# A change to a kernel

A Trainium2 kernel in Tile. Each change is traced through the code before it is run; then its result is given, and at the end why.

## The inputs

From the reference program:

~~~python
D_MODEL = 1024
BATCH = 1
SEQ = 512
DEPTH = 1
HEAD_DIM = 128
HEADS_PER_GROUP = 4
DILATED_GROUPS = ((128, 1), (512, 4), (2048, 16))
N_GROUPS = 3
N_ATTN_HEADS = N_GROUPS * HEADS_PER_GROUP
ATTN_QKV_WIDTH = N_ATTN_HEADS * HEAD_DIM
ATTN_OUT_WIDTH = HEADS_PER_GROUP * HEAD_DIM
BAND_BLOCK = 128
LRU_WIDTH = D_MODEL
LRU_HEADS = 4
LRU_HEAD_DIM = LRU_WIDTH // LRU_HEADS
CONV_WIDTH = 4
LRU_C = 8.0
D_FF = 2816
REL_BUCKETS = 32
REL_MAX_DISTANCE = 2048
NORM_EPS = 1e-6
N_BRANCHES = 2
W_IN_COLS = 3 * ATTN_QKV_WIDTH + 2 * LRU_WIDTH + N_BRANCHES * D_MODEL
kernel_name = "hybrid_dilated_attn_rglru_macaron"
_drawn_inputs = setup_inputs
def setup_inputs(seed: int = 0) -> dict:
    key = jax.random.key(seed)
    ks = jax.random.split(key, 32)
    f32 = jnp.float32
    def w(k, shape, fan_in):
        return jax.random.normal(k, shape, f32) * (fan_in ** -0.5)
    def gain(k):
        return 1.0 + 0.05 * jax.random.normal(k, (DEPTH, D_MODEL), f32)
    a0 = jax.random.uniform(ks[20], (DEPTH, LRU_WIDTH), f32, 0.9, 0.999)
    s = a0 ** (1.0 / LRU_C)
    a_param = jnp.log(s) - jnp.log1p(-s)
    return {
        "x": jax.random.normal(ks[0], (BATCH, SEQ, D_MODEL), f32),
        "ffn1_norm_pre": gain(ks[1]),
        "ffn1_norm_post": gain(ks[2]),
        "ffn1_w_gate": w(ks[3], (DEPTH, D_MODEL, D_FF), D_MODEL),
        "ffn1_w_up": w(ks[4], (DEPTH, D_MODEL, D_FF), D_MODEL),
        "ffn1_w_down": w(ks[5], (DEPTH, D_FF, D_MODEL), D_FF),
        "mix_norm_pre": gain(ks[6]),
        "mix_norm_post": gain(ks[7]),
        "w_in": w(ks[8], (DEPTH, D_MODEL, W_IN_COLS), D_MODEL),
        "rel_bias_table": 0.2 * jax.random.normal(ks[9], (REL_BUCKETS, N_ATTN_HEADS), f32),
        "conv_w": w(ks[10], (DEPTH, CONV_WIDTH, LRU_WIDTH), CONV_WIDTH),
        "conv_b": 0.02 * jax.random.normal(ks[11], (DEPTH, LRU_WIDTH), f32),
        "lru_w_x": w(ks[12], (DEPTH, LRU_HEADS, LRU_HEAD_DIM, LRU_HEAD_DIM), LRU_HEAD_DIM),
        "lru_b_x": 0.02 * jax.random.normal(ks[13], (DEPTH, LRU_HEADS, LRU_HEAD_DIM), f32),
        "lru_w_a": w(ks[14], (DEPTH, LRU_HEADS, LRU_HEAD_DIM, LRU_HEAD_DIM), LRU_HEAD_DIM),
        "lru_b_a": 0.02 * jax.random.normal(ks[15], (DEPTH, LRU_HEADS, LRU_HEAD_DIM), f32),
        "lru_a_param": a_param,
        "w_attn_branch": w(ks[16], (DEPTH, ATTN_OUT_WIDTH, D_MODEL), ATTN_OUT_WIDTH),
        "w_rec_branch": w(ks[17], (DEPTH, LRU_WIDTH, D_MODEL), LRU_WIDTH),
        "w_out": w(ks[18], (DEPTH, D_MODEL, D_MODEL), D_MODEL),
        "ffn2_norm_pre": gain(ks[21]),
        "ffn2_norm_post": gain(ks[22]),
        "ffn2_w_gate": w(ks[23], (DEPTH, D_MODEL, D_FF), D_MODEL),
        "ffn2_w_up": w(ks[24], (DEPTH, D_MODEL, D_FF), D_MODEL),
        "ffn2_w_down": w(ks[25], (DEPTH, D_FF, D_MODEL), D_FF),
    }
def setup_inputs(seed=0):
    import zlib
    import numpy as np
    out = dict(_drawn_inputs(seed))
    spreads = {}
    factors = {'lru_b_x': 8.0, 'lru_b_a': 8.0, 'ffn2_norm_post': 3.566}
    for name, (base, spread) in spreads.items():
        noise = np.random.default_rng([zlib.crc32(name.encode()), seed]).standard_normal(out[name].shape)
        drawn = base * np.exp(spread * noise) if base else spread * noise
        out[name] = __import__('jax').numpy.asarray(drawn.astype(out[name].dtype))
    for name, factor in factors.items():
        out[name] = (out[name] * factor).astype(out[name].dtype)
    return out
~~~

## The kernel

This version passes the check below. Parts that the changes do not touch are left out, as marked.

~~~python
import math
from contextlib import ExitStack
import numpy as np
import concourse.bass as bass
import concourse.tile as tile
from concourse import mybir
from concourse._compat import with_exitstack
F32 = mybir.dt.float32
F32R = mybir.dt.float32r
AF = mybir.ActivationFunctionType
ALU = mybir.AluOpType
AX = mybir.AxisListType
P = 128
T = 512
D = 1024
KC = D // P
NF = 22
FF_PARTS = ((0, 4), (4, 8), (8, 12), (12, 16), (16, 22))
# ... lines 19 to 23 left out
HB = 256
# ... lines 25 to 27 left out
AHEAD = 100
EVAC = 200
NFIRST = 5
WARM = 10
VALUES = (0, 1, 2)
QKB = 6
CB = 6
GATE1 = ((), (0, 1), (2, 3, 4), (5, 6, 7))
# ... lines 36 to 41 stand in the diff
    order = [("std", f) for f in range(NSTD[n])]
    after = {FF_PARTS[a + 1][0] + i: (a, i) for a in SEVEN[n] for i in range(len(SEVEN_STEPS))}
    if 0 not in SEVEN[n]:
        order += [("down", 0, 0), ("down", 0, 1)]
    ready = False
    for f in range(NSTD[n], NF):
        if not ready:
            order.append(("prep", f))
        if f in after:
            order.append(("prepd",) + after[f])
        ready = f + 1 < NF
        if ready:
            order.append(("prep", f + 1))
        if f in after:
            order.append(("seeds",) + after[f])
        order.append(("prod", f))
        if f in after:
            order.append(("down7",) + after[f])
# ... lines 60 to 65 stand in the diff
        for kk in range(part_blocks(a)):
            plan.append((("down", n, a, half, kk), 1024))
    def ffn(n):
        for ev in ffn_order(n):
            if ev[0] == "std":
                plan.append((("gate", n, ev[1]), 1024))
                plan.append((("up", n, ev[1]), 1024))
            elif ev[0] == "prep":
                plan.append((("gu", n, ev[1]), 2048))
            elif ev[0] == "down":
                down(n, *ev[1:])
            elif ev[0] == "prepd":
                for q in SEVEN_RAW[ev[2]]:
                    plan.append((("dq", n, ev[1], q), 1024))
        for half in range(2):
            down(n, len(FF_PARTS) - 1, half)
    def values(g):
        for k in range(4):
            plan.append((("v", g, k), 1024))
    def qk(h):
        for g in range(NG):
            plan.append((("pair", g * 4 + h, 12 + g * 4 + h), 2048))
    ffn(1)
    del plan[:4]
    for k in range(KC):
        plan.insert(k, (("start", k), 512))
    for g in VALUES:
        values(g)
    for h in range(NH):
        qk(h)
    for c in range(0, KC, 2):
        plan.append((("pair", 52 + c, 53 + c), 2048))
    for m in range(KC):
        plan.append((("attn", m), 512))
# ... lines 100 to 110 stand in the diff
        for kk in range(4):
            plan.append((("out", half, kk), 1024))
    ffn(2)
    return plan
def stream_groups():
    groups, cur, w = [], [], 0
    for key, width in stream_plan():
        if w + width > RAW_W or (cur and cur[0][0][0] == "start"):
            groups.append(cur)
            cur, w = [], 0
        cur.append((key, w, width))
        w += width
    groups.append(cur)
# ... lines 124 to 132 left out
def hybrid_layer(ctx: ExitStack, tc: tile.TileContext, xT: bass.AP, xN: bass.AP, wst: bass.AP,
                 first: bass.AP, rows: bass.AP, consts: bass.AP, bias: bass.AP, out: bass.AP):
    nc = tc.nc
    DVE, ACT, PE = nc.vector, nc.scalar, nc.tensor
    cpool = ctx.enter_context(tc.tile_pool(name="cpool", bufs=1))
    bpool = ctx.enter_context(tc.tile_pool(name="bpool", bufs=6))
    wpool = ctx.enter_context(tc.tile_pool(name="wpool", bufs=4))
    tpool = ctx.enter_context(tc.tile_pool(name="tpool", bufs=4))
    npool = ctx.enter_context(tc.tile_pool(name="npool", bufs=1))
    psum = ctx.enter_context(tc.tile_pool(name="psum", bufs=1, space=bass.MemoryType.PSUM))
    dpool = ctx.enter_context(tc.tile_pool(name="dpool", bufs=1, space=bass.MemoryType.DRAM))
# ... lines 144 to 148 left out
    facc = cpool.tile([P, KC, T], F32, name="facc")
    hs = {}
    def new_h():
        hs["t"] = [bpool.tile([P, 4, T], F32, name="h", tag="b") for _ in range(2)]
    def hm(m, sl=slice(0, T)):
        return hs["t"][m // 4][:, m % 4, sl]
    def hb(b, sl=slice(0, D)):
        return hs["t"][b // 2].rearrange("p k t -> p (k t)")[:, b % 2 * D:b % 2 * D + D][:, sl]
# ... lines 157 to 162 left out
    same = cst[:, P:2 * P]
# ... lines 164 to 167 left out
    state = {"g": 0, "i": 0, "off": 0, "raw": None, "ahead": AHEAD}
    def raw_of(key):
        g, i = state["g"], state["i"]
        grp = groups[g]
        if i == 0:
            w = grp[-1][1] + grp[-1][2]
            raw = wpool.tile([P, RAW_W], F32, name="raw", tag="raw", bufs=2)
            src = bass.AP(tensor=wst.tensor, offset=wst.offset + state["off"], ap=[[w, P], [1, w]])
# ... lines 176 to 180 left out
        src = state["raw"][:, o:o + w]
# ... lines 182 to 186 left out
    def fetch(key, slot=None, ahead=0):
        with tc.high_priority(offset=ahead if slot else state["ahead"]):
            src = raw_of(key)
            w = src.shape[-1]
            t = slot() if slot else w8() if w > 512 else w4()
            split(t[:, 0, :w], t[:, 1, :w], src)
            return t[:, 0, :w], t[:, 1, :w]
    def w8():
        return wpool.tile([P, 2, 1024], F32R, name="w8", tag="w8", bufs=4)
    def w4():
        return wpool.tile([P, 2, 512], F32R, name="w4", tag="w4", bufs=2)
    def big(shape, dt=F32R):
        return bpool.tile(shape, dt, name="big", tag="b")
    def fetch_start():
        raws = [wpool.tile([P, RAW_W], F32, name="raw", tag="raw", bufs=2) for _ in range(2)]
# ... lines 202 to 222 left out
    def acc_ps():
        return psum.tile([P, T], F32, name="acc", tag="acc", bufs=5)
    def aux_ps():
        return psum.tile([P, T], F32, name="aux", tag="aux", bufs=3)
# ... lines 227 to 229 left out
        PE.matmul(ps, wh, xh, start=first, stop=False)
        PE.matmul(ps, wh, xl, start=False, stop=False)
        PE.matmul(ps, wl, xh, start=False, stop=last)
    class Act:
        def __init__(self, hi, lo):
            self.hi, self.lo, self.n = hi, lo, len(hi)
# ... lines 236 to 238 left out
    def gemm(ps, wt, x, sl=slice(0, T), ks=None):
        n = x.n
        a, b = k128(wt[0], n), k128(wt[1], n)
        for k in ks or range(n):
            mm3(ps, a[:, k, :], b[:, k, :], x.hi[k][:, sl], x.lo[k][:, sl], k == 0, k == n - 1)
# ... lines 244 to 256 left out
    HALVES = (slice(0, HB), slice(HB, T))
# ... lines 258 to 270 left out
        DVE.scalar_tensor_tensor(v, tot, more, y, op0=ALU.add, op1=ALU.mult)
# ... lines 272 to 291 left out
        with tc.high_priority(offset=EVAC):
# ... lines 293 to 300 left out
        ACT.activation(q, src, AF.Square, accum_out=t)
        return t
    def tokens(ps, ws, x, b, fill=lambda: None, ks=None):
# ... lines 304 to 322 left out
    def last_product(key, nk, x, added, grow, slots, block, fills={}, apart=False):
        sums = {}
        warm(eps)
        for half, fs in enumerate(FHALVES):
# ... lines 327 to 330 left out
            for b in range(4):
# ... lines 332 to 336 left out
                src, y = ps, fb(b, fs)
                if added:
                    DVE.tensor_add(y, ps, y)
                    src = y
# ... lines 341 to 345 left out
    class Boundary:
# ... lines 347 to 349 left out
        def block(self, b, sums):
# ... lines 351 to 353 left out
            r = root([square(hb(b, fs)) for fs in FHALVES], 1.0)
            us = []
            for fs in FHALVES:
                u = tmp("u")
                DVE.scalar_tensor_tensor(u, hb(b, fs), r, self.grow[:, fs], op0=ALU.mult, op1=ALU.mult)
                us.append(u)
            self.u[b] = us
        def turn(self, b):
            for i, u in enumerate(self.u.pop(b)):
# ... lines 363 to 365 left out
                src = ps.rearrange("p (k t) -> p k t", k=4)
                hi, lo = (t[:, :, b * P:(b + 1) * P] for t in (self.his[i], self.los[i]))
                ACT.activation(hi, src, AF.Copy)
                DVE.tensor_sub(lo, src, hi.bitcast(F32))
                ACT.activation(fb(b, FHALVES[i]), ps, AF.Copy)
    def act_of(his, los):
        return Act([his[k // 4][:, k % 4, :] for k in range(8)], [los[k // 4][:, k % 4, :] for k in range(8)])
    def x_forms(gname, r, pool):
        spool[0] = pool
# ... lines 375 to 377 left out
        def form(name, src, tile_=None):
            v = tile_ if tile_ is not None else big([P, 2, 4, HB])
            t[name] = v[:, 0], v[:, 1]
            split(v[:, 0], v[:, 1], src)
# ... lines 382 to 384 left out
        def sum2():
            d[2] = pool.tile([P, 4, HB], F32, name="t2", tag="s", bufs=2)
            DVE.scalar_tensor_tensor(d[2], x11, -1.0, d[1], op0=ALU.mult, op1=ALU.subtract)
        def scaled():
            for m in range(KC):
                DVE.scalar_tensor_tensor(hm(m), hm(m), col(gname, m), r, op0=ALU.mult, op1=ALU.mult)
# ... lines 391 to 399 left out
        def third():
            form("p6", d[2], tx_slot(pool))
            DVE.scalar_tensor_tensor(d[2], d[2], -1.0, x10, op0=ALU.mult, op1=ALU.subtract)
            form("p3", x11)
        def fourth():
            form("p4", d[2])
# ... lines 406 to 419 stand in the diff
            t[name] = tuple(z[i][:, :, HALVES[j]] for z in (his, los))
        def copies():
            for name in ("p1", "p2", "p3"):
                v = big([P, 2, 4, HB])
                for i in range(2):
                    nc.gpsimd.dma_start(v[:, i], t[name][i])
                t[name] = v[:, 0], v[:, 1]
        def form(name, v, src):
            t[name] = tuple(v[:, i].rearrange("p b (k t) -> p k b t", k=4) for i in range(2))
            split(v[:, 0], v[:, 1], src)
        def early():
            if copied:
                copies()
            d[1], d[2] = (pool.tile([P, 2, T], F32, name="ts", tag="s", bufs=2) for _ in range(2))
            DVE.tensor_sub(d[1], quarter(0, 0), x01)
            DVE.scalar_tensor_tensor(d[2], x11, -1.0, d[1], op0=ALU.mult, op1=ALU.subtract)
            DVE.tensor_sub(x01, x11, x01)
        def middle():
            form("p6", slot(), d[2])
            DVE.scalar_tensor_tensor(d[2], d[2], -1.0, x10, op0=ALU.mult, op1=ALU.subtract)
            form("p5", big([P, 2, 2, T]), d[1])
        def late():
            form("p7", big([P, 2, 2, T]), x01)
# ... lines 443 to 453 stand in the diff
            a, b, c, d = w8(), w8(), w8(), w4()
            split(a[:, 0, :], a[:, 1, :], raw[:, 1024:2048])
            DVE.tensor_add(g1, s12[:, 0, :], g1)
            split(b[:, 0, :], b[:, 1, :], s12.rearrange("p s c -> p (s c)"))
            split(c[:, 0, :], c[:, 1, :], raw[:, 0:1024])
            split(d[:, 0, :], d[:, 1, :], g1)
            lo, hi = slice(0, 512), slice(512, 1024)
            return {"p1": a[:, :, lo], "p2": a[:, :, hi], "p6": b[:, :, lo], "p5": b[:, :, hi],
                    "p7": c[:, :, lo], "p4": c[:, :, hi], "p3": d}
    def seventh(t, w, p, ps, start):
        if len(t[p][0].shape) == 4:
            ps = ps.rearrange("q (b t) -> q b t", b=2)
        for k in range(4):
            ks = slice(k * P, (k + 1) * P)
            wh, wl, xh, xl = w[p][:, 0, ks], w[p][:, 1, ks], t[p][0][:, k], t[p][1][:, k]
# ... lines 469 to 486 stand in the diff
        c5 = copy(z)
# ... lines 488 to 502 stand in the diff
            seventh(t, w, p, ps, start)
        def copy(ps):
            c = tpool.tile([P, HB], F32, name="c", tag="c", bufs=CB)
            with tc.high_priority(offset=EVAC):
                ACT.activation(c, ps, AF.Copy)
            return c
        def sum_of(dst, ps, c):
            with tc.high_priority(offset=EVAC):
                DVE.tensor_add(dst, seen(ps), seen(c))
# ... lines 512 to 514 left out
        sum_of(g[0], y, c1)
        product("p6", b, False)
        c6 = copy(b)
        product("p5", z, True)
        c5 = copy(z)
        product("p7", b, False)
        c7 = copy(b)
        sum_of(u[1], c7, c5)
        product("p4", y, True)
        sum_of(u[0], y, c7)
        product("p3", z, False)
        sum_of(g[1], z, c6)
    def ffn(n, x, r, forms_x, apool, pss):
        t, steps = forms_x
        acts, sevens = {}, {}
        def f32r_big():
            return apool.tile([P, 4, T], F32R, name="xf", tag="xf", bufs=4)
        def part_of(f):
            return next(a for a, (f0, f1) in enumerate(FF_PARTS) if f < f1)
        def act_at(f):
            a = part_of(f)
            i = f - FF_PARTS[a][0]
            if a == 0:
                if i == 0:
                    acts[0] = apool.tile([P, 8, T], F32R, name="act", tag="e", bufs=1)
                at = acts[0]
            else:
                if i == 0:
                    acts[a] = apool.tile([P, 4, T], F32R, name="act4", tag="tt", bufs=1)
                elif i % 2 == 0:
# ... lines 545 to 548 left out
        def part(a):
            his, los = zip(*(acts["at", f] for f in range(*FF_PARTS[a])))
            return Act(his, los)
        def into(f, put):
            a = part_of(f)
            if a not in SEVEN[n]:
                u = tmp("u")
                put(u, lambda ap: ap)
                split(*act_at(f), u)
                return
            i = f - FF_PARTS[a][0]
            if i == 0:
                sevens[a] = {"tt": apool.tile([P, 4, 2, HB], F32, name="tt", tag="tt", bufs=1)}
            x = sevens[a]
            tt = x["tt"]
            put(tt[:, i // 2 * 2:i // 2 * 2 + 2, i % 2, :], lambda ap: ap.rearrange("p (q t) -> p q t", q=2))
            q = tt.rearrange("p q j t -> p q (j t)")
            def pair(*ps):
                v = f32r_big().rearrange("p (s c) t -> p s (c t)", s=2)
                for k, p in enumerate(ps):
                    x[p] = v[:, :, k * T:k * T + T]
                return v
            def form(v, src):
                split(v[:, 0], v[:, 1], src)
            if i == (1 if a else 3):
                pair("p1", "p7")
                form(x["p1"], q[:, 0])
                DVE.tensor_sub(q[:, 0], q[:, 0], q[:, 1])
            if i == 3:
                with tc.high_priority(offset=AHEAD):
                    DVE.tensor_sub(q[:, 1], q[:, 3], q[:, 1])
                    form(x["p7"], q[:, 1])
                    two = pair("p6", "p4")
                    v = f32r_big().rearrange("p c t -> p (c t)")
                    x["p5"] = v[:, 0:2 * T].rearrange("p (s t) -> p s t", s=2)
                    form(x["p5"], q[:, 0])
                    DVE.scalar_tensor_tensor(q[:, 0], q[:, 3], -1.0, q[:, 0], op0=ALU.mult, op1=ALU.subtract)
                    DVE.scalar_tensor_tensor(q[:, 1], q[:, 0], -1.0, q[:, 2], op0=ALU.mult, op1=ALU.subtract)
                    form(two, tt[:, 0:2].rearrange("p q j t -> p (q j t)"))
                    form(pair("p2", "p3"), tt[:, 2:4].rearrange("p q j t -> p (q j t)"))
        def std_out(psg, psu, f):
            g = tmp("g")
            if r is None:
                ACT.activation(g, psg, AF.Silu)
                into(f, lambda dst, v: DVE.tensor_mul(dst, v(psu), v(g)))
                return
            u = tmp("u0")
            DVE.tensor_mul(g, psg, r)
            ACT.activation(g, g, AF.Silu)
            DVE.tensor_mul(u, psu, r)
            into(f, lambda dst, v: DVE.tensor_mul(dst, v(u), v(g)))
        def down(a, half):
            ws = [fetch(("down", n, a, half, kk)) for kk in range(part_blocks(a))]
            late = [aux_ps() for _ in range(3)] if half == 0 else []
            if late:
                tokens_late(late, ws, part(a))
            for b in range(4):
                if late:
                    ps = late.pop(0)
                else:
                    ps = aux_ps()
                    tokens(ps, ws, part(a), b)
                ACT.activation(fb(b, FHALVES[half]), ps, AF.Copy)
# ... lines 612 to 623 stand in the diff
            into(f, lambda dst, v: DVE.scalar_tensor_tensor(dst, v(g), -1.0, v(u), op0=ALU.mult, op1=ALU.mult))
        def d_forms(a, i):
            x, w = sevens[a], {}
            def form(name, src):
                w[name] = w8()
                split(w[name][:, 0, :], w[name][:, 1, :], src)
            with tc.high_priority(offset=AHEAD):
                raw = [raw_of(("dq", n, a, q)) for q in SEVEN_RAW[i]]
                if i == 0:
                    x["sum"] = apool.tile([P, 2, D], F32, name="sum", tag="wd", bufs=1)[:, 0, :]
                sd = x["sum"]
                if i == 0:
                    g0, u0 = raw
                    form("p1", g0)
                    DVE.tensor_add(sd, g0, u0)
                    form("p7", sd)
                elif i == 1:
                    u1, = raw
                    form("p4", u1)
                    DVE.tensor_add(sd, sd, u1)
                    form("p6", sd)
                elif i == 2:
                    u0, u1 = raw
                    DVE.tensor_add(u0, u0, u1)
                    form("p5", u0)
                else:
                    g1, = raw
                    form("p2", g1)
                    DVE.tensor_add(sd, sd, g1)
# ... lines 653 to 657 left out
        def quarter(o, half):
            return facc.rearrange("p (b h) t -> p b h t", h=2)[:, o:o + 2, half, :]
        def sum_at(p):
            if p in outs:
                o, half, sign = outs[p]
                return quarter(o, half), sign
            return acts["ea"][:, extra.index(p)], 1.0
# ... lines 665 to 668 left out
        def seed(a, p, k):
            if "ea" not in acts:
                acts["ea"] = apool.tile([P, 4, 2, T], F32, name="ea", tag="e", bufs=1)
            ps = seeded[p, k] = aux_ps()
            if follows(a, p):
                src, sign = sum_at(p)
                ACT.activation(ps, src[:, k], AF.Copy, scale=sign)
        def down7(a, i, w):
            x = sevens[a]
            gs = groups(i)
            for m, (p, k) in enumerate(gs):
# ... lines 680 to 687 left out
                dst, sign = sum_at(p)
# ... lines 689 to 711 left out
        for ev in ffn_order(n):
# ... lines 713 to 730 left out
            elif ev[0] == "down7":
                down7(*ev[1:], forms.pop("d"))
            else:
                prod(ev[1], forms.pop(ev[1]))
        a = len(FF_PARTS) - 1
        return lambda half, kk: ("down", n, a, half, kk), part_blocks(a), part(a)
    def act_two(pool):
        ts = [pool.tile([P, 4, T], F32R, name="xf", tag="xf", bufs=4) for _ in range(4)]
        return ts[:2], ts[2:]
    def spare(pool):
        def of(t):
            return t[:, 0:4, :].rearrange("p (s k) t -> p s (k t)", s=2)
        return {"e": lambda: of(pool.tile([P, 8, T], F32R, name="act", tag="e", bufs=1)),
                "tt": lambda: of(pool.tile([P, 4, T], F32R, name="act", tag="tt", bufs=1)),
                "xf": lambda: of(pool.tile([P, 4, T], F32R, name="xf", tag="xf", bufs=4)),
                "tx": lambda: tx_slot(pool).rearrange("p s k t -> p s (k t)")}
    ff1 = ExitStack()
    ap1 = ff1.enter_context(tc.tile_pool(name="act1", bufs=1))
    new_h()
    u1 = act_of(*act_two(ap1))
    acc = npool.tile([P, T], F32, name="acc", tag="acc", bufs=1)
    warm(eps)
    wu = aux_ps()
    for _ in range(WARM):
        PE.matmul(wu[:, :P], ones, ones, start=True, stop=True)
    wts = fetch_start()
    pss = [acc_ps() for _ in range(4)]
    r1 = npool.tile([P, T], F32, name="r", tag="r", bufs=1)
    for k in range(KC):
        wh, wl, raw = wts[k]
        split(wh, wl, raw)
        pre_norm(u1, "g1a", k, FULL)
        sq_add(acc, lambda s: hm(k, s), FULL, k == 0)
        if k == KC - 1:
            rstd(acc, r1, FULL)
        for j in range(4):
            js = slice(j * P, (j + 1) * P)
            mm3(pss[j], wh[:, js], wl[:, js], u1.hi[k], u1.lo[k], k == 0, k == KC - 1)
    nc.sync.dma_start(cst, consts)
    end1 = ffn(1, u1, r1, x_forms("g1a", r1, ap1), ap1, pss)
    new_h()
    for b in range(4):
        nc.gpsimd.dma_start(hb(b), xN[b])
    grow1, grow2 = gains(ap1, 0, 1)
    um_t = [big([P, 4, T]) for _ in range(4)]
    um = act_of(um_t[:2], um_t[2:])
    kept_m = dpool.tile([4, P, D], F32, name="kept_m")
    bd1 = Boundary(0.5, grow2, um_t[:2], um_t[2:], kept_m)
    def block1(b, sums):
        bd1.block(b, sums)
        if b >= 2:
# ... lines 782 to 787 stand in the diff
        apool = apool_cm.__enter__()
        def nat(ap):
            return ap.rearrange("q (b p r) -> q p b r", b=4, p=4)
        def pbr(ap):
            return ap.rearrange("q (p b r) -> q p b r", p=4, b=4)
        vals = {}
        def values(g, first=False):
            if g:
                vals[g] = apool.tile([P, 4, T], F32, name="vals", tag=f"v{g}")
            else:
                vals[g] = tpl.tile([P, 8, T], F32, name="vals", tag="attn")[:, 0:4, :]
            ws = [fetch(("v", g, k)) for k in range(4)] if first else [None] * 4
            pss = [acc_ps() for _ in range(4)] if g != VALUES[1] else [aux_ps(), aux_ps(), aux_ps(), acc_ps()]
            def part(kk, bs):
                wh, wl = (w.rearrange("p (k c) -> p k c", k=2) for w in ws[kk])
                for b in bs:
                    bl = slice(b * P, (b + 1) * P)
                    for i in range(2):
                        k = 2 * kk + i
                        PE.matmul(pss[b], um.hi[k][:, bl], wh[:, i, :], start=k == 0, stop=False)
                        PE.matmul(pss[b], um.hi[k][:, bl], wl[:, i, :], start=False, stop=False)
                        PE.matmul(pss[b], um.lo[k][:, bl], wh[:, i, :], start=False, stop=k == KC - 1)
# ... lines 810 to 816 left out
            else:
                for kk in range(4):
                    ws[kk] = fetch(("v", g, kk))
                    part(kk, range(4))
                for b in range(4):
                    ACT.activation(vals[g][:, b, :], pss[b], AF.Copy)
            if g == 0:
                nv = apool.tile([P, 4, T], F32, name="vals", tag="vn")
                for b in range(4):
# ... lines 826 to 832 stand in the diff
        steps[0]()
        values(VALUES[1])
        steps[1]()
        values(VALUES[2])
        pairs = [[(g * 4 + hd, 12 + g * 4 + hd) for g in range(NG)] for hd in range(NH)]
        order = [("pair",) + p for ps in pairs for p in ps] + [("pair", 52 + c, 53 + c) for c in range(0, KC, 2)]
        forms = {order[0]: w_forms(order[0])}
        steps[2]()
        def pair_of(key):
            i = order.index(key)
            if i + 1 < len(order):
                forms[order[i + 1]] = w_forms(order[i + 1])
            return forms.pop(key)
        def qk(hd):
            q, k = [], []
            for g in range(NG):
                w = pair_of(("pair",) + pairs[hd][g])
                tq, tk = (apool.tile([P, T], F32, name="qk", tag="qk", bufs=QKB) for _ in range(2))
                if g == 0:
                    seven(t, w, acc_ps()[:, :HB], *([nat(x)[:, 2 * i:2 * i + 2] for i in range(2)] for x in (tq, tk)),
                          seen=lambda ap: ap.rearrange("q (p b r) -> q p b r", p=2, b=4))
                else:
                    seven(t, w, acc_ps()[:, :HB], *([x[:, h] for h in HALVES] for x in (tq, tk)))
                q.append(tq)
                k.append(tk)
            cs = slice(hd * P, (hd + 1) * P)
            return q, k, [vals[g][:, :, cs] for g in range(NG)]
        qkvs = {0: qk(0)}
        scale = -1.0 / math.sqrt(P)
        def attend(hd, heads):
            q, k, vt = heads
            bs = apool.tile([P, 512], F32, name="bs", tag="bs", bufs=1)
            nc.sync.dma_start(bs, bias[hd])
            st = apool.tile([P, 2, NG, 4], F32, name="st", tag="st", bufs=2)
            stn = apool.tile([P, 2, 4], F32, name="stn", tag="stn", bufs=2)
# ... lines 868 to 874 left out
            DVE.scalar_tensor_tensor(p0[0][:, 0:128], sp[0][:, 0:128], scale, bs[:, 128:256],
                                     op0=ALU.mult, op1=ALU.add)
            DVE.scalar_tensor_tensor(p0[0][:, 128:384], sp[0][:, 128:384], scale, bs[:, 0:256],
                                     op0=ALU.mult, op1=ALU.add)
            DVE.scalar_tensor_tensor(p0[1].rearrange("q (b c) -> q b c", b=2),
                                     sp[1].rearrange("q (b c) -> q b c", b=2), scale,
                                     bs[:, None, 0:256].to_broadcast([P, 2, 256]),
                                     op0=ALU.mult, op1=ALU.add)
# ... lines 883 to 920 left out
            e = apool.tile([P, NG, 4], F32, name="e", tag="e", bufs=2)
            DVE.tensor_tensor(e, nm[:, None, :].to_broadcast([P, NG, 4]), st[:, 0], op=ALU.subtract)
            ACT.activation(e, e, AF.Exp)
            d = apool.tile([P, NG, 4], F32, name="d", tag="d", bufs=2)
            DVE.tensor_mul(d, e, st[:, 1])
            tot = apool.tile([P, 4], F32, name="tot", tag="tot", bufs=2)
# ... lines 927 to 930 left out
            w0 = apool.tile([P, 4, 1], F32, name="w0", tag="w0", bufs=2)
# ... lines 932 to 941 left out
            for g in (1, 2):
                pv = pg[g - 1]
                DVE.tensor_mul(pv, pv, e[:, g, :, None].to_broadcast([P, 4, P]))
                pts.append(transposed(3 + g, [pv[:, b, :] for b in range(4)]))
            for b in range(4):
                DVE.tensor_scalar(win[b], win[b], w0[:, b, :], None, op0=ALU.mult)
# ... lines 948 to 955 left out
            for i, (b, j) in enumerate(((0, 0), (1, 0), (1, 1), (2, 1), (2, 2), (3, 2), (3, 3))):
# ... lines 957 to 959 left out
            ACT.activation(attn.hi[hd], om, AF.Copy)
            DVE.tensor_sub(attn.lo[hd], om, attn.hi[hd].bitcast(F32))
        for hd in range(NH):
            attend(hd, qkvs.pop(hd))
            if hd + 1 < NH:
                qkvs[hd + 1] = qk(hd + 1)
        for c in range(0, KC, 2):
            g, u = tmp("g"), tmp("u")
            seven(t, pair_of(("pair", 52 + c, 53 + c)), acc_ps()[:, :HB], [g[:, h] for h in HALVES],
                  [u[:, h] for h in HALVES])
# ... lines 970 to 987 stand in the diff
            return lpool.tile([P, 8], F32, name=name)
        o, w = SMALL["ap"]
        av = sm[:, o:o + w]
        na, ab, ex, zz, z2, po = (s8(n) for n in ("na", "ab", "ex", "zz", "z2", "po"))
        sp4, sp8 = s8("sp4"), s8("sp8")
        DVE.tensor_scalar(na, av, -1.0, None, op0=ALU.mult)
        DVE.tensor_tensor(ab, av, na, op=ALU.min)
        ACT.activation(ex, ab, AF.Exp)
        DVE.tensor_scalar(zz, ex, 2.0, None, op0=ALU.add)
# ... lines 997 to 1003 left out
        DVE.tensor_mul(po, po, zz)
        DVE.tensor_scalar(na, na, 0.0, None, op0=ALU.max)
        DVE.scalar_tensor_tensor(po, po, 2.0, na, op0=ALU.mult, op1=ALU.add)
        DVE.tensor_scalar(sp4, po, 4.0, None, op0=ALU.mult)
        DVE.tensor_scalar(sp8, po, -8.0, None, op0=ALU.mult)
        def ip(ap):
# ... lines 1010 to 1024 stand in the diff
                                                 op0=ALU.mult, op1=ALU.add)
                    split(rec.hi[c], rec.lo[c], xc)
# ... lines 1027 to 1032 stand in the diff
                ge = lpool.tile([P, T], F32, name="ge", tag="ge", bufs=6)
                with tc.high_priority(offset=EVAC):
                    DVE.tensor_copy(ge, ps)
                gels[hd].append(ge)
        def gelus(hds):
            for hd in hds:
                for ge in gels[hd]:
                    ACT.activation(ge, ge, AF.Gelu_apprx_tanh)
        def sigmoids():
            while late:
                c = late.pop(0)
                ACT.activation(sig[:, c, :], sig[:, c, :], AF.Sigmoid)
        def gate1(hd):
            for c in GATE1[hd]:
                ps = acc_ps()
                gemm(ps, fetch(("in", 60 + c)), um)
                with tc.high_priority(offset=EVAC):
                    DVE.tensor_copy(sig[:, c, :], ps)
                late.append(c)
        def gates_of(hd):
            wh, wl = fetch(("lru", hd))
# ... lines 1054 to 1057 left out
            for w, bn in ((1, "ba"), (0, "bx")):
                for j in range(2):
                    ps = aux_ps() if w or not j else acc_ps()
                    for i in range(2):
                        js = slice(j * P, (j + 1) * P)
                        mm3(ps, a_[:, w, i, js], b_[:, w, i, js], rec.hi[2 * hd + i], rec.lo[2 * hd + i],
                            i == 0, i == 1)
                    g = lpool.tile([P, T], F32, name="gt", tag="gt", bufs=6)
                    ACT.activation(g, ps, AF.Sigmoid, bias=col(bn, 2 * hd + j))
                    gs[w, j] = g
            return [gs[1, j] for j in range(2)], [gs[0, j] for j in range(2)]
        def recur(hd, gel, gas, gxs):
            cs = (2 * hd, 2 * hd + 1)
            ths, rs = [tmp("th") for _ in cs], [tmp("r0") for _ in cs]
            for c, th, ga in zip(cs, ths, gas):
                ACT.activation(th, ga, AF.Tanh, scale=sp4[:, c:c + 1])
            for c, r0, ga in zip(cs, rs, gas):
                ACT.activation(r0, ga, AF.Exp, scale=sp8[:, c:c + 1])
            for r0, th, ga in zip(rs, ths, gas):
                ACT.activation(r0, r0, AF.Copy, bias=0.5, scale=0.5)
                DVE.scalar_tensor_tensor(ga, th, 1.0, r0, op0=ALU.add, op1=ALU.mult)
                DVE.scalar_tensor_tensor(r0, ga, 2.0, r0, op0=ALU.subtract, op1=ALU.mult)
                DVE.tensor_mul(ga, th, r0)
            for c, gx in zip(cs, gxs):
                DVE.tensor_mul(gx, gx, sig[:, c, :])
            for th in ths:
                ACT.activation(th, th, AF.Sqrt)
            for ga in gas:
                ACT.activation(ga, ga, AF.Copy, bias=1.0, scale=2.0)
            for c, r0, th, ga, gx, ge in zip(cs, rs, ths, gas, gxs, gel):
                DVE.scalar_tensor_tensor(th, th, -2.0, r0, op0=ALU.mult, op1=ALU.mult)
                DVE.tensor_mul(gx, gx, th)
# ... lines 1090 to 1097 stand in the diff
                {"conv": conv, "branch": branch, "gate1": gate1}[what](hd)
                if what == "branch" and hd % 2:
                    gelus((hd - 1, hd))
        sigmoids()
        state["ahead"] = AHEAD
        lpool_cm.__exit__(None, None, None)
        mg = act_big("mg")
        wts, pss = [fetch(("rec", c)) for c in range(3)], [acc_ps() for _ in range(3)]
        for ks in (range(6), (6,), (7,)):
            for wt, ps in zip(wts, pss):
                gemm(ps, wt, rec, ks=ks)
        for c in range(KC):
            if c < 3:
                ps = pss[c]
            else:
                ps = acc_ps()
                gemm(ps, fetch(("rec", c)), rec)
# ... lines 1115 to 1120 stand in the diff
    kept = dpool.tile([4, P, D], F32, name="kept")
    grow3, grow4 = gains(ap2, 2, 3)
    bd2 = Boundary(1.0, grow4, his, los, kept)
    slots = [spare(ap2)[i] for i in ("e", "tt", "tx")] + [w8]
    last_product(lambda half, kk: ("out", half, kk), 4, mg, False, grow3, slots, bd2.block,
                 {(1, 3): lambda: (bd2.turn(0), bd2.turn(1))})
    keys = [(w, 2, i) for i in range(NSTD[2]) for w in ("gate", "up")]
    pss = gemm_first(keys[:NFIRST], u2, [spare(ap2)["tx"]],
                     {3: [lambda: bd2.turn(2)], 4: [lambda: bd2.turn(3)]})
    end2 = ffn(2, u2, None, forms_of(u2, his, los, ap2, True), ap2, pss)
    new_h()
    for b in range(4):
        nc.gpsimd.dma_start(hb(b), kept[b])
    grow5, _ = gains(ap2, 4)
    def block2(b, sums, z):
        r = root(sums, 0.5)
        for fs, y in zip(FHALVES, (fb(b, FHALVES[0]), z)):
            DVE.scalar_tensor_tensor(hb(b, fs), y, r, hb(b, fs), op0=ALU.mult, op1=ALU.add)
            nc.sync.dma_start(out[b][:, fs], hb(b, fs))
# ... lines 1140 to 1147 left out
def _bias(table):
# ... lines 1149 to 1157 left out
    for hd in range(NH):
        for g, (sl, s, d, m) in enumerate(((slice(0, 256), s0, 1, m0), (slice(256, 384), s1, 4, m1),
                                           (slice(384, 512), s1, 4, m2))):
            vals = table[:, g * 4 + hd][_bucket(np.maximum(s, 0) * d)]
            res[hd, :, sl] = np.where(m, vals, np.float32(NEG))
# ... lines 1163 to 1172 left out
def _block(key, a):
# ... lines 1174 to 1176 left out
    if kind in ("down", "out"):
        if kind == "out":
            w, r0, half = a["w_out"], key[2] * 2 * P, key[1]
        else:
            w, r0, half = a[f"ffn{key[1]}_w_down"], (FF_PARTS[key[2]][0] + key[4] * 2) * P, key[3]
        return w[r0:r0 + 2 * P, half * T:(half + 1) * T].reshape(2, P, T).transpose(1, 0, 2)
    if kind == "dq":
        half, i = "gu".index(key[3][0]), int(key[3][1])
# ... lines 1185 to 1204 left out
def kernel(**inputs):
# ... lines 1206 to 1215 left out
        parts.append(np.concatenate([_block(k, a).reshape(P, w) for k, _, w in grp], axis=1).reshape(-1))
# ... lines 1217 to 1227 left out
    args = [nc.dram_tensor(n, v.shape, mybir.dt.from_np(v.dtype), kind="ExternalInput").ap()
            for n, v in arrays.items()]
    args.append(nc.dram_tensor("out_0_dram", (4, P, D), F32, kind="ExternalOutput").ap())
# ... lines 1231 to 1236 left out
~~~

## The check

Each version is built for the chip and then run in the instruction-level simulator with its race detector on. The run must end, and the outputs must be finite and agree with the reference within bounds. A version can fail by a data race, a semaphore race, a deadlock, NaN or inf, wrong values, a read of memory that it has not written, or a refusal by the build. The simulator fills memory that was never written with NaN and refuses most reads of bytes that still belong to an earlier tile. Tile gives a tile its slot at its first write; tiles of one tag take their slots in the order in which the code first writes them, while other ready work may be reordered; a deadlock over slots is found when the kernel is built.

## Change 1, to the kernel above

~~~diff
--- before.py
+++ after.py
@@ -36,6 +36,8 @@
 LRU_ORDER = (("conv", 0), ("branch", 0), ("branch", 1), ("conv", 1), ("gates", 0), ("branch", 2), ("conv", 2),
              ("gates", 1), ("gate1", 1), ("branch", 3), ("gates", 2), ("conv", 3), ("gate1", 2), ("gates", 3),
              ("gate1", 3))
+PAIRED = LRU_ORDER[:4]
+COLUMN = {"conv": 36, "branch": 44, "gate1": 60}
 SEVEN_STEPS = (("p1", "p7"), ("p4", "p6"), ("p5",), ("p2", "p3"))
 SEVEN_RAW = (("g0", "u0"), ("u1",), ("u0", "u1"), ("g1",))
 def ffn_order(n):
@@ -60,6 +62,9 @@
     return order
 def part_blocks(a):
     return (FF_PARTS[a][1] - FF_PARTS[a][0]) // 2
+def pair_key(what, h):
+    c = COLUMN[what] + 2 * h
+    return "pair", c, c + 1
 def stream_plan():
     plan = []
     def down(n, a, half):
@@ -100,11 +105,11 @@
     for what, h in LRU_ORDER:
         if what == "gates":
             plan.append((("lru", h), 1024))
+        elif (what, h) in PAIRED:
+            plan.append((pair_key(what, h), 2048))
         else:
-            cs = GATE1[h] if what == "gate1" else (2 * h, 2 * h + 1)
-            o = {"conv": 36, "branch": 44, "gate1": 60}[what]
-            for c in cs:
-                plan.append((("in", o + c), 1024))
+            for c in GATE1[h] if what == "gate1" else (2 * h, 2 * h + 1):
+                plan.append((("in", COLUMN[what] + c), 1024))
     for m in range(KC):
         plan.append((("rec", m), 1024))
     for half in range(2):
@@ -406,14 +411,18 @@
         return t, [scaled, first, second, third, fourth]
     def tx_slot(pool, bufs=1):
         return pool.tile([P, 2, 4, HB], F32R, name="tx", tag="tx", bufs=bufs)
-    def forms_of(x, his, los, pool, copied):
+    def forms_of(x, his, los, pool, copied, rb=None):
         spool[0] = pool
         fx = facc.rearrange("p k t -> p (k t)").rearrange("p (b c) -> p b c", b=4)
         def quarter(i, j):
             return fx[:, 2 * j:2 * j + 2, i * T:i * T + T]
+        two = []
         def slot():
-            return tx_slot(pool, 1 if copied else 2).rearrange("p s k t -> p s (k t)").rearrange(
-                "p s (b c) -> p s b c", b=2)
+            if not copied and not two:
+                two.extend(rb()[:, 4 * i:4 * i + 4, :].rearrange("p (s j) t -> p s j t", s=2) for i in range(2))
+            if two:
+                return two.pop(0)
+            return tx_slot(pool).rearrange("p s k t -> p s (k t)").rearrange("p s (b c) -> p s b c", b=2)
         x01, x10, x11 = quarter(0, 1), quarter(1, 0), quarter(1, 1)
         t, d = {}, {}
         for name, i, j in (("p1", 0, 0), ("p2", 1, 0), ("p3", 1, 1)):
@@ -443,11 +452,12 @@
             form("p4", big([P, 2, 2, T]) if copied else slot(), d[2])
         return t, [early, middle, late]
     spool = [None]
-    def w_forms(key):
-        with tc.high_priority(offset=AHEAD):
+    def w_forms(key, s12=None):
+        with tc.high_priority(offset=state["ahead"]):
             raw = raw_of(key)
             u0, u1, g0, g1 = (raw[:, i * 512:(i + 1) * 512] for i in range(4))
-            s12 = spool[0].tile([P, 2, 512], F32, name="s12", tag="s", bufs=2)
+            if s12 is None:
+                s12 = spool[0].tile([P, 2, 512], F32, name="s12", tag="s", bufs=2)
             DVE.tensor_add(s12[:, 1, :], u0, u1)
             DVE.tensor_add(s12[:, 0, :], s12[:, 1, :], g0)
             DVE.tensor_add(u0, u0, g0)
@@ -469,18 +479,14 @@
             PE.matmul(ps, wh, xh, start=start and k == 0, stop=False, skip_group_check=True)
             PE.matmul(ps, wh, xl, start=False, stop=False, skip_group_check=True)
             PE.matmul(ps, wl, xh, start=False, stop=k == 3, skip_group_check=True)
-    def seven_on(t, w, g, u):
+    def seven_on(t, w, g0, g1, u0, u1):
         b, z, y, v = (acc_ps()[:, :HB] for _ in range(4))
-        lo, hi = HALVES
         def copy(ps, dst=None):
             if dst is None:
                 dst = tpool.tile([P, HB], F32, name="c", tag="c", bufs=CB)
             with tc.high_priority(offset=EVAC):
                 ACT.activation(dst, ps, AF.Copy)
             return dst
-        def sum_of(dst, ps, c):
-            with tc.high_priority(offset=EVAC):
-                DVE.tensor_add(dst, ps, c)
         seventh(t, w, "p1", b, True)
         copy(b, y)
         seventh(t, w, "p5", z, True)
@@ -488,15 +494,14 @@
         seventh(t, w, "p6", b, False)
         c6 = copy(b)
         seventh(t, w, "p2", y, False)
-        ACT.activation(g[:, lo], y, AF.Silu)
+        g0(y)
         seventh(t, w, "p7", b, False)
         copy(b, v)
-        sum_of(u[:, hi], b, c5)
+        u1(b, c5)
         seventh(t, w, "p3", z, False)
-        sum_of(g[:, hi], z, c6)
-        ACT.activation(g[:, hi], g[:, hi], AF.Silu)
+        g1(z, c6)
         seventh(t, w, "p4", v, False)
-        return v
+        u0(v)
     def seven(t, w, z, g, u, seen=lambda ap: ap):
         b, y = acc_ps()[:, :HB], acc_ps()[:, :HB]
         def product(p, ps, start):
@@ -612,12 +617,21 @@
         def prod(f, w):
             g, u = tmp("g"), tmp("u")
             if f >= FIRST_ON[n]:
-                v = seven_on(t, w, g, u)
-                def put(dst, view):
-                    for q, (h, src) in enumerate(zip(HALVES, (v, u[:, HALVES[1]]))):
-                        DVE.scalar_tensor_tensor(dst[:, q] if len(dst.shape) == 3 else dst[:, h], g[:, h], -1.0, src,
-                                                 op0=ALU.mult, op1=ALU.mult)
-                into(f, put)
+                lo, hi = HALVES
+                def g1(z, c6):
+                    with tc.high_priority(offset=EVAC):
+                        DVE.tensor_add(g[:, hi], z, c6)
+                    ACT.activation(g[:, hi], g[:, hi], AF.Silu)
+                def u1(b, c5):
+                    with tc.high_priority(offset=EVAC):
+                        DVE.tensor_add(u[:, hi], b, c5)
+                def u0(v):
+                    def put(dst, view):
+                        for q, (h, src) in enumerate(zip(HALVES, (v, u[:, hi]))):
+                            DVE.scalar_tensor_tensor(dst[:, q] if len(dst.shape) == 3 else dst[:, h], g[:, h], -1.0,
+                                                     src, op0=ALU.mult, op1=ALU.mult)
+                    into(f, put)
+                seven_on(t, w, lambda y: ACT.activation(g[:, lo], y, AF.Silu), g1, u0, u1)
                 return
             seven(t, w, acc_ps()[:, :HB], [g[:, h] for h in HALVES], [u[:, h] for h in HALVES])
             ACT.activation(g, g, AF.Silu)
@@ -782,6 +796,10 @@
             bd1.turn(b - 2)
     last_product(*end1, True, grow1, [spare(ap1)[i] for i in ("xf", "e", "tx")], block1)
     ff1.close()
+    kpool_cm = tc.tile_pool(name="keep", bufs=1)
+    kpool = kpool_cm.__enter__()
+    def rec_half():
+        return kpool.tile([P, 8, T], F32R, name="rb", tag="rb")
     with ExitStack() as mx:
         tpl = mx.enter_context(tc.tile_pool(name="attn_out", bufs=1))
         apool_cm = tc.tile_pool(name="attention", bufs=1)
@@ -826,7 +844,7 @@
                     for p in range(4):
                         nc.gpsimd.dma_start(nv[32 * p:32 * p + 32, b, :], vals[g][32 * b:32 * b + 32, p, :])
                 vals[g] = nv
-        t, steps = forms_of(um, um_t[:2], um_t[2:], apool, False)
+        t, steps = forms_of(um, um_t[:2], um_t[2:], apool, False, rec_half)
         values(VALUES[0], True)
         attn_t = tpl.tile([P, 8, T], F32R, name="attn", tag="attn")
         attn = Act([attn_t[:, i, :] for i in range(4)], [attn_t[:, 4 + i, :] for i in range(4)])
@@ -970,18 +988,25 @@
             ACT.activation(facc[:, c, :], g, AF.Sigmoid)
             ACT.activation(facc[:, c + 1, :], u, AF.Sigmoid, scale=-1.0)
         apool_cm.__exit__(None, None, None)
-        new_h()
-        for b in range(4):
-            nc.gpsimd.dma_start(hb(b), kept_m[b])
         for c in range(KC):
             ps = acc_ps()
             gemm(ps, fetch(("attn", c)), attn)
             DVE.tensor_mul(facc[:, c, :], ps, facc[:, c, :])
     with ExitStack() as mx:
         rpool = mx.enter_context(tc.tile_pool(name="rec", bufs=1))
-        rec_t = rpool.tile([P, 16, T], F32R, name="rec")
-        rec = Act([rec_t[:, i, :] for i in range(8)], [rec_t[:, 8 + i, :] for i in range(8)])
+        rec_t = rpool.tile([P, 8, T], F32R, name="rec")
+        rec = Act([rec_t[:, i, :] for i in range(4)], [rec_t[:, 4 + i, :] for i in range(4)])
+        rec.n = KC
         sig = rpool.tile([P, KC, T], F32, name="sig")
+        state["ahead"] = EVAC + AHEAD
+        paired = {}
+        def prepare(i):
+            paired[PAIRED[i]] = w_forms(pair_key(*PAIRED[i]), sig[:, 4 + i % 2 * 2:6 + i % 2 * 2, :])
+        def pair_next(key):
+            if PAIRED.index(key) + 1 < len(PAIRED):
+                prepare(PAIRED.index(key) + 1)
+            return paired.pop(key)
+        prepare(0)
         lpool_cm = tc.tile_pool(name="lru", bufs=1)
         lpool = lpool_cm.__enter__()
         def s8(name):
@@ -1010,15 +1035,39 @@
             return ap.rearrange("q (i p) -> q p i", p=4)
         def pi(ap):
             return ap.rearrange("q (p i) -> q p i", p=4)
+        def pairs_to(w, g, u, view, half):
+            def up(dst, ps, sign):
+                with tc.high_priority(offset=EVAC):
+                    if sign > 0:
+                        DVE.tensor_copy(half(dst, 0), view(ps))
+                    else:
+                        DVE.tensor_scalar(half(dst, 0), view(ps), -1.0, None, op0=ALU.mult)
+            def low(dst, ps, c, sign):
+                with tc.high_priority(offset=EVAC):
+                    if sign > 0:
+                        DVE.tensor_add(half(dst, 1), view(ps), view(c))
+                    else:
+                        DVE.scalar_tensor_tensor(half(dst, 1), view(ps), -1.0, view(c), op0=ALU.mult, op1=ALU.subtract)
+            seven_on(t, w, lambda y: up(g, y, 1), lambda z, c: low(g, z, c, 1), lambda v: up(u, v, -1),
+                     lambda b, c: low(u, b, c, -1))
         def conv(hd):
+            xrs = {}
+            def xr_of(c):
+                xrs[c] = lpool.tile([P, 3 + T], F32, name="xr", tag="xr", bufs=2)
+                DVE.memset(xrs[c][:, 0:3], 0.0)
+                return ip(xrs[c][:, 3:])
+            if ("conv", hd) in PAIRED:
+                w = pair_next(("conv", hd))
+                pairs_to(w, *(xr_of(2 * hd + i) for i in range(2)), lambda ap: ap.rearrange("q (p i) -> q p i", p=2),
+                         lambda x, i: x[:, 2 * i:2 * i + 2, :])
             for c in (2 * hd, 2 * hd + 1):
-                ps = acc_ps()
-                gemm(ps, fetch(("in", 36 + c)), um)
-                xr = lpool.tile([P, 3 + T], F32, name="xr", tag="xr", bufs=2)
-                DVE.memset(xr[:, 0:3], 0.0)
-                xc = sig[:, c, :]
+                if c not in xrs:
+                    ps = acc_ps()
+                    gemm(ps, fetch(("in", 36 + c)), um)
+                    with tc.high_priority(offset=EVAC):
+                        DVE.tensor_copy(xr_of(c), pi(ps))
+                xr, xc = xrs[c], sig[:, c, :]
                 with tc.high_priority(offset=EVAC):
-                    DVE.tensor_copy(ip(xr[:, 3:]), pi(ps))
                     ACT.activation(xc, xr[:, 3:], AF.Identity, bias=col("cb", c), scale=col("cw", 3 * 8 + c))
                     for t in (2, 1, 0):
                         DVE.scalar_tensor_tensor(xc, xr[:, t:t + T], col("cw", t * 8 + c), xc,
@@ -1027,6 +1076,11 @@
         gels, late = {}, []
         def branch(hd):
             gels[hd] = []
+            if ("branch", hd) in PAIRED:
+                w = pair_next(("branch", hd))
+                gels[hd] = [lpool.tile([P, T], F32, name="ge", tag="ge", bufs=6) for _ in range(2)]
+                pairs_to(w, *gels[hd], lambda ap: ap, lambda x, i: x[:, HALVES[i]])
+                return
             for c in (2 * hd, 2 * hd + 1):
                 ps = acc_ps()
                 gemm(ps, fetch(("in", 44 + c)), um)
@@ -1090,8 +1144,14 @@
                 DVE.tensor_tensor_scan(th, ga, gx, 0.0, op0=ALU.mult, op1=ALU.add)
                 DVE.tensor_mul(pi(ge), ip(th), pi(ge))
                 split(rec.hi[c], rec.lo[c], ge)
-        state["ahead"] = EVAC + AHEAD
         for what, hd in LRU_ORDER:
+            if len(paired) == 0 and rec.hi[4:] == [] and (what, hd) not in PAIRED:
+                rec_t = rec_half()
+                rec.hi += [rec_t[:, i, :] for i in range(4)]
+                rec.lo += [rec_t[:, 4 + i, :] for i in range(4)]
+                new_h()
+                for b in range(4):
+                    nc.gpsimd.dma_start(hb(b), kept_m[b])
             if what == "gates":
                 recur(hd, gels.pop(hd), *gates_of(hd))
             else:
@@ -1115,6 +1175,7 @@
             DVE.tensor_mul(sig[:, c, :], ps, sig[:, c, :])
             DVE.tensor_add(sig[:, c, :], sig[:, c, :], facc[:, c, :])
             split(mg.hi[c], mg.lo[c], sig[:, c, :])
+    kpool_cm.__exit__(None, None, None)
     ap2 = ctx.enter_context(tc.tile_pool(name="act2", bufs=1))
     his, los = act_two(ap2)
     u2 = act_of(his, los)
~~~

### Trace

**1. The hunks in order.**
- `PAIRED` holds conv 0, branch 0, branch 1 and conv 1. `COLUMN` and `pair_key` are new names.
- The stream plan emits four 2048-wide pair blocks in place of eight 1024-wide `in` blocks.
- `forms_of` takes `rb`. Its p6 and p4 slots become two halves of one `rb` tile instead of `tx` with bufs=2.
- `w_forms` takes an optional `s12` and uses `state["ahead"]`.
- `seven_on` takes four sinks, and `prod` supplies them.
- A `keep` pool is added with tag `rb`, `[P, 8, T]`.
- `new_h()` and its loads from `kept_m` move into the LRU loop.
- `rec_t` is halved, and its second half comes from `rec_half()`. `sig` lends `s12` storage.
- `conv` and `branch` get paired paths. `kpool` closes before `act2` opens.

**2. Does the weight stream stay in step?** The plan after the eight `attn` blocks is pair(36,37), pair(44,45), pair(46,47), pair(38,39), `lru` 0, then `in` 48. The calls run as follows: eight `fetch(("attn", c))`, then `prepare(0)` for conv 0. `conv(0)` calls `prepare(1)`, branch 0. `branch(0)` calls `prepare(2)`, branch 1. `branch(1)` calls `prepare(3)`, conv 1. `conv(1)` has index 3, and 3+1 < 4 is false, so it prepares nothing. `gates(0)` then fetches `lru` 0, and branch 2 fetches 44+4 = 48. The two sequences are equal. The pair case of `_block` is left out, but it already serves 52 to 59 as blocks of the same `w_in`.

**3. Which member is first, and what is its sign?** The passing code has `pair` = (q, k), with q going to `g` and k to `u`. It uses `scale = -1/sqrt(P)` and `AF.Sigmoid, scale=-1.0` for `u`, so `u` arrives negated and `g` does not. The new code gives `g` to column 2hd and `u` to 2hd+1. It writes `up(g, y, 1)` and `low(g, z, c, 1)` = z + c6. It writes `up(u, v, -1)` = -v and `low(u, b, c, -1)` = (b·-1) - c5 = -(b+c5). The old `u` high half was b + c5 with a later factor -1.0 in `put`, so the signs agree.

**4. Token order in conv.** The old copy was `ip(xr[:, 3:]) <- pi(ps)`, where PSUM column p·128+i goes to time 4i+p. In the new one, half 0 is columns 0..255 viewed as p=0,1 by i=0..127, written to `x[:, 0:2, :]`. Half 1 is columns 256..511, p=2,3, written to `x[:, 2:4, :]`. All operands are `[128, 2, 128]`. `memset` fills columns 0..2 of `xr`, so columns 0..514 are all written before the taps read them. Branch uses an identity view, which matches `pi(ge)` in `recur`.

**5. Operands.** `low` reads one PSUM operand, and `c` lies in the SBUF pool `tpool`. The Trainium skill's PSUM page allows a VectorE instruction only one PSUM tensor input, and that holds. Outputs are fp32 in SBUF. `tensor_scalar` and `tensor_copy` read a single PSUM source.

**6. Is the name `t` in `pairs_to` right?** `conv` has a local loop variable `t` over (2, 1, 0). `pairs_to` is a sibling function, so it sees the outer `t` from `t, steps = forms_of(...)`. No printed line at that level rebinds it before the LRU loop. Lines 997 to 1003 are left out.

**7. Are the forms still alive?** p1 to p3 are views of `um_t`, which the later `gemm(..., um)` also reads. p5 and p7 are `big` tiles, so tag `b` holds 4+2 = 6 of 6 slots. The old `new_h()` would need two of them. It is moved to the first non-paired event, ("gates", 0), after the code of all four `seven_on` calls, so its loads wait only for readers that stand earlier. `hb` and `hm` are not used in between in printed code: the attention gates write `facc`, and `recur` uses `tmp` and `ge`. `bd2.block` reads `hb` afterwards.

**8. The `rb` tile.** `slot()` is called first for p6. `two` is empty, so `rb()` gives `[P, 8, T]`, and each four-row half becomes `[P, 2, 2, T]`. p4 pops the second half. `form` needs `v[:, i]` as `[P, 2, 512]`, which fits. The second `rec_half()` has the same tag with bufs=1. Its first write is `split(rec.hi[4], ...)` in `conv(2)`, after the last p4 read in `conv(1)`, and no earlier reader depends on it. Is any `rec` index above 3 needed earlier? conv 0 and conv 1 write 0..3, and `gates(0)` uses 0 and 1. None is. `rec.n = KC` gives `gemm` eight k-blocks, and by then both lists hold eight. With `copied=True`, `not copied` is false and `two` stays empty, so `tx_slot` is used as before.

**9. `sig` as `s12`.** i=0 and i=2 use rows 4,5, and i=1 and i=3 use rows 6,7. conv 0 and 1 write rows 0..3. Rows 4,5 get `xc` only in `conv(2)`, after the `b` split has read them in code order, and the same tile handle carries that dependency. `[P, 2, 512]` flattens contiguously for `"p s c -> p (s c)"`.

**10. Slots for the weights.** Each pair needs three of four `w8` and one of two `w4`. `prepare(1)` can write one `w8` while pair 0 is held. The other two wait for reads by `seven_on` of pair 0, which needs nothing from pair 1. The larger ahead value (300) could pull `prepare(0)` forward past the `attn` fetches. First writes within tags `raw` and `w4` keep code order, so it cannot take their slots and close a cycle.

**11. PSUM seeds.** `copy(b, y)` and `copy(b, v)` are ScalarE writes, followed by matmuls with `start=False`. The skill's PSUM page says such a matmul adds only where the written bit is set, so stale cleared bits in columns 0..255 would lose the seed. Who used the banks last? The eight `gemm(ps, fetch(("attn", c)), attn)` calls each write 512 columns of an `acc` bank. The four `seven` calls before them use three `acc` tiles each, all over columns 0..255. That makes 20 tiles over five banks, and every one leaves bits 0..255 set. Within the paired run, z and b start with `start=True` over 0..255. y and v set theirs by accumulation. Only a bank skipped by all 20 tiles could differ, and the printed lines do not show such a skip. `seven_on` holds four of five banks, and their first writes b, y, z, v depend on no later tile.

**12. FFN use of `seven_on`.** The sinks run at the old positions: Silu on y, `u1` after `copy(b, v)`, `g1` after p3, and `u0` after p4. `u0` calls `into` with the same `put`. Nothing changes there.

**13. Space and pool nesting.** `rb` is 16 KiB per partition, and the two `tx` slots it replaces were 8 KiB each. In the recurrent phase `rec` loses 16 KiB and `rb` supplies it. `keep` opens before `mx` and closes after it, before `act2`, so the nesting holds. `ge` peaks at six tiles (branches 0, 1, 2), as before. `xr` needs two of two: conv 1's memsets wait for conv 0's taps.

**14. Weighing.** No step leads to a fault. The riskiest new access is the seed in `y` and `v` outside the FFN, closed by the `attn` gemms that write all 512 columns before it. After it comes the reuse of `rb`, closed by the order of `conv(1)` before `rec_half()`. The left-out lines leave a small remainder. The forecast is that the version will pass.

Verdict before the run: it passes the check (chance of passing: 86 in 100).

### Result

The version deadlocked.

~~~text
DeadlockException: Deadlock detected!
Tile bs_5071 (needed by I-5072, InstDMACopy from kernel.py::883) is waiting for a slot of tag 'bs' (without tag= or offset=, a tile's tag is its name) of pool 'attention' (bufs=1); all of that tag's slots are held by bs_4594.
Tile h_7305 (needed by I-7307, InstDMACopy from kernel.py::1154) is waiting for a slot of tag 'b' of pool 'bpool' (bufs=6); all of that tag's slots are held by big_3383, big_3384, big_3385, big_3386, big_4086, big_4229.
Tile rb_4082 (needed by I-4232, InstActivation from kernel.py::226) is waiting for a slot of tag 'rb' (without tag= or offset=, a tile's tag is its name) of pool 'keep' (bufs=1); all of that tag's slots are held by rb_4081.
Tile raw_4831 (needed by I-4832, InstDMACopy from kernel.py::181) is waiting for a slot of tag 'raw' (without tag= or offset=, a tile's tag is its name) of pool 'wpool' (bufs=2); all of that tag's slots are held by raw_4474, raw_4711.
Tile qk_4730 (needed by I-4761, InstTensorTensor from kernel.py::516) is waiting for a slot of tag 'qk' (without tag= or offset=, a tile's tag is its name) of pool 'attention' (bufs=6); all of that tag's slots are held by qk_4253, qk_4254, qk_4373, qk_4374, qk_4493, qk_4494.
Tile w8_4482 (needed by I-4489, InstActivation from kernel.py::226) is waiting for a slot of tag 'w8' (without tag= or offset=, a tile's tag is its name) of pool 'wpool' (bufs=4); all of that tag's slots are held by w8_4218, w8_4242, w8_4362, w8_4481.
Tile acc_4732 (needed by I-4776, InstMatmult from kernel.py::479) is waiting for a slot of tag 'acc' (without tag= or offset=, a tile's tag is its name) of pool 'psum' (bufs=5); all of that tag's slots are held by acc_4257, acc_4377, acc_4497, acc_4733, acc_4734.
If the tiles on a line above must be live at the same time, raise bufs= for their tag or give some of them another tag.
  line 1292, in kernel: with _tile.TileContext(nc) as tc:
~~~

## Trying a fix

The message has `rb_4082` waiting for tag `rb` (bufs=1) of pool `keep`, held by `rb_4081`. The line `two.extend(rb()[:, 4 * i:4 * i + 4, :]...` calls `rb()` inside the generator expression, hence once for each `i`. It makes two 16 KiB tiles and takes one half of each, so step 8's single tile is false. p6 sits in `rb_4081`, which paired products read through `conv(1)`. p4 needs `rb_4082`, but the first `seven` already reads p4 as well as p6, so neither can proceed. The waits for `qk`, `w8`, `raw`, `acc`, `bs` and `h` follow from those stalled products. A repair can call `rb()` once and cut both halves from that tile; bufs=2 would spend another 16 KiB on unused halves.

~~~diff
--- before.py
+++ after.py
@@ -420,5 +420,6 @@
         def slot():
             if not copied and not two:
-                two.extend(rb()[:, 4 * i:4 * i + 4, :].rearrange("p (s j) t -> p s j t", s=2) for i in range(2))
+                whole = rb()
+                two.extend(whole[:, 4 * i:4 * i + 4, :].rearrange("p (s j) t -> p s j t", s=2) for i in range(2))
             if two:
                 return two.pop(0)
~~~

With one tile, p6 and p4 share the only `rb` slot, and `rec_half()` in the LRU loop asks for it again only after `conv(1)` has read both. The two `h` tiles then follow p5 and p7 in tag `b`. The pool's declared space is unchanged. The deadlock may have hidden numerical faults: the seeds of `y` and `v` rest on written bits, and the paired paths have not yet been run. Both traced correctly, so passing is likely. Chance of passing: 85 in 100.

The patched version passed the check.

The patched version passed the check, though it was not run on a chip. The run confirms that one `rb` tile serves both halves and that no second fault lay behind the deadlock for this check. It does not show that each other hunk is right by itself. The patch cures the fault: it adds no wait, gives up no part of the change and leaves the pool's declared space as it was.

## Why change 1 failed

The check's text decides the case: Tile gives a tile its slot at its first write, and a deadlock over slots is found when the kernel is built. Two tiles that must be live together therefore need two slots of their tag. Before the change, `slot()` made one tile per call from `tx_slot(pool, 1 if copied else 2)`, whose two slots held p6 and p4 side by side. In the failing version the first call of `slot()` makes two tiles, and their tag has one slot.

On a chip. The build stops while the instructions are being ordered, so no program exists and nothing reaches a chip.

The trace in hindsight. Step 8 went wrong. It says "`two` is empty, so `rb()` gives `[P, 8, T]`, and each four-row half becomes `[P, 2, 2, T]`." It took one call for granted and did not run the generator for i=0 and i=1. `rb()` stands left of `for`, and `rec_half` sets no `bufs` of its own in a pool with `bufs=1`. Tracing those two trips shows two tiles against one slot before any run. Step 8 also calls the `rec_half()` of the LRU loop "the second"; in the failing version it is the third call, and in the patched version it is the second.

Step 1 already holds the same error: it says that the p6 and p4 slots become "two halves of one `rb` tile", while the code gives each of them half of a tile of its own. The 16 KiB of step 13 is right, since it is the size of one `rb` tile and, with `bufs=1`, of the tag's space; a count of space alone does not show that two tiles need it at once. Step 10 looked for cycles only among the weight tags, so its conclusion did not cover `rb`. Step 14 then ranked the reuse of `rb` in the LRU loop and never asked about a second tile inside `slot()`.

To carry over. When a change cuts several views from one pool tile inside a comprehension or generator, count how often the allocating call itself runs, and compare the tiles live together with the tag's `bufs`.
